# A change to a kernel

A Trainium2 kernel in raw Bass. Each change is traced through the code before it is run; then its result is given, and at the end why.

## The inputs

From the reference program:

~~~python
D_MODEL = 1024
BATCH = 1
SEQ = 1024
DEPTH = 1
ATT_HEAD_DIM = 64
ATT_HEADS_PER_GROUP = 8
ATT_GROUPS = ((128, 1), (512, 4), (2048, 16))
ATT_N_HEADS = ATT_HEADS_PER_GROUP * len(ATT_GROUPS)
ATT_WIDTH = ATT_N_HEADS * ATT_HEAD_DIM
ATT_OUT_WIDTH = ATT_HEADS_PER_GROUP * ATT_HEAD_DIM
ATT_BLOCK = 128
ROPE_THETA = 500000.0
ROPE_DIM = ATT_HEAD_DIM // 4
HGRN_EXPAND = 128
HGRN_HEADS = D_MODEL // HGRN_EXPAND
HGRN_KEY_DIM = HGRN_EXPAND
HGRN_VAL_DIM = D_MODEL // HGRN_HEADS
HGRN_WIDTH = HGRN_HEADS * HGRN_KEY_DIM
HGRN_V_WIDTH = HGRN_HEADS * HGRN_VAL_DIM
HGRN_CHUNK = 64
N_BRANCH = 2
MIX_IN_WIDTH = 3 * ATT_WIDTH + 2 * HGRN_WIDTH + 2 * HGRN_V_WIDTH + N_BRANCH * D_MODEL
D_FF = 2816
PLE_DIM = 256
ALPHA = (2 * DEPTH) ** 0.25
BETA = (8 * DEPTH) ** -0.25
LN_EPS = 1e-5
RMS_EPS = 1e-6
kernel_name = "hybrid_dilated_attn_hgrn2_macaron_deepnorm"
_drawn_inputs = setup_inputs
def setup_inputs(seed: int = 0) -> dict:
    key = jax.random.key(seed)
    ks = jax.random.split(key, 24)
    f32 = jnp.float32
    def nrm(k, shape, scale):
        return jax.random.normal(k, shape, f32) * scale
    def gain(k, shape):
        return 1.0 + 0.05 * jax.random.normal(k, shape, f32)
    def bias(k, shape):
        return 0.02 * jax.random.normal(k, shape, f32)
    x = jax.random.normal(ks[0], (BATCH, SEQ, D_MODEL), f32)
    p = jax.random.normal(ks[1], (DEPTH, BATCH, SEQ, PLE_DIM), f32)
    start = jax.random.randint(ks[2], (BATCH, 1), 0, 4096, dtype=jnp.int32)
    positions = start + jnp.arange(SEQ, dtype=jnp.int32)[None, :]
    return {
        "x": x,
        "p": p,
        "positions": positions,
        "ffn1_w_in": nrm(ks[3], (DEPTH, D_MODEL, 2 * D_FF), D_MODEL ** -0.5),
        "ffn1_w_out": nrm(ks[4], (DEPTH, D_FF, D_MODEL), BETA * D_FF ** -0.5),
        "ln1_g": gain(ks[5], (DEPTH, D_MODEL)),
        "ln1_b": bias(ks[6], (DEPTH, D_MODEL)),
        "w_mix_in": nrm(ks[7], (DEPTH, D_MODEL, MIX_IN_WIDTH), D_MODEL ** -0.5),
        "hgrn_lb_logits": nrm(ks[8], (DEPTH + 1, HGRN_WIDTH), 0.5),
        "hgrn_norm_g": gain(ks[9], (DEPTH, HGRN_V_WIDTH)),
        "w_proj_attn": nrm(ks[10], (DEPTH, ATT_OUT_WIDTH, D_MODEL), ATT_OUT_WIDTH ** -0.5),
        "w_proj_hgrn": nrm(ks[11], (DEPTH, HGRN_V_WIDTH, D_MODEL), HGRN_V_WIDTH ** -0.5),
        "w_mix_out": nrm(ks[12], (DEPTH, D_MODEL, D_MODEL), BETA * D_MODEL ** -0.5),
        "ln2_g": gain(ks[13], (DEPTH, D_MODEL)),
        "ln2_b": bias(ks[14], (DEPTH, D_MODEL)),
        "ffn2_w_in": nrm(ks[15], (DEPTH, D_MODEL, 2 * D_FF), D_MODEL ** -0.5),
        "ffn2_w_out": nrm(ks[16], (DEPTH, D_FF, D_MODEL), BETA * D_FF ** -0.5),
        "ln3_g": gain(ks[17], (DEPTH, D_MODEL)),
        "ln3_b": bias(ks[18], (DEPTH, D_MODEL)),
        "ple_w_proj": nrm(ks[19], (DEPTH, PLE_DIM, D_MODEL), BETA * PLE_DIM ** -0.5),
        "ple_w_gate": nrm(ks[20], (DEPTH, D_MODEL, D_MODEL), D_MODEL ** -0.5),
    }
def setup_inputs(seed=0):
    import zlib
    import numpy as np
    out = dict(_drawn_inputs(seed))
    spreads = {}
    factors = {'hgrn_lb_logits': 6.108, 'hgrn_norm_g': 7.347, 'ln2_b': 2.962, 'ln3_b': 3.028}
    for name, (base, spread) in spreads.items():
        noise = np.random.default_rng([zlib.crc32(name.encode()), seed]).standard_normal(out[name].shape)
        drawn = base * np.exp(spread * noise) if base else spread * noise
        out[name] = __import__('jax').numpy.asarray(drawn.astype(out[name].dtype))
    for name, factor in factors.items():
        out[name] = (out[name] * factor).astype(out[name].dtype)
    return out
~~~

## The kernel

This version passes the check below. Parts that the changes do not touch are left out, as marked.

~~~python
import math
import numpy as np
import concourse.bass as bass
from concourse import mybir
from contextlib import ExitStack
F32 = mybir.dt.float32
F32R = mybir.dt.float32r
I32 = mybir.dt.int32
U8 = mybir.dt.uint8
ACT = mybir.ActivationFunctionType
ALU = mybir.AluOpType
P = 128
SEQ = 1024
DM = 1024
HALF = 512
KT = DM // P
TT = SEQ // P
D_FF = 2816
FT = D_FF // P
FFN_STEPS = FT // 2
ALPHA = 2.0 ** 0.25
LN_EPS = 1e-5
# ... lines 23 to 25 left out
DH = 64
ROPE_DIM = 16
ROPE_THETA = 500000.0
ATT_SCALE = DH ** -0.5
HEADS = 8
# ... lines 31 to 49 left out
SLOTS = 4
FFN_SLOT = [0, 1, 2, 0, 3, 2]
class Step:
    def __init__(self, sem):
        self.sem, self.count = sem, 0
    def after(self, eng, instruction):
        self.count += 1
        instruction.then_inc(self.sem, 1)
        eng.wait_ge(self.sem, self.count)
class Weights:
    def __init__(self, nc, ctx, dram):
        self.dram = dram
        self.raw = ctx.enter_context(nc.sbuf_tensor("w_raw", [P, RAW_SLOTS, DM], F32))
        self.hi = ctx.enter_context(nc.sbuf_tensor("w_hi", [P, SLOTS, DM], F32R))
        self.lo = ctx.enter_context(nc.sbuf_tensor("w_lo", [P, SLOTS, DM], F32R))
        self.raw_ready = [ctx.enter_context(nc.semaphore(f"w_raw_ready{s}")) for s in range(RAW_SLOTS)]
        self.hi_ready = ctx.enter_context(nc.semaphore("w_hi_ready"))
        self.ready = ctx.enter_context(nc.semaphore("w_ready"))
        self.used = ctx.enter_context(nc.semaphore("w_used"))
    def load(self, sp, base, j, i=0, per=0):
        u = base + j + per * i
        sp.wait_ge(self.ready, u + 1)
        sp.dma_start(self.raw[:, j % 2, :], self.dram[u, :, :]).then_inc(self.raw_ready[j % 2], 16)
    def split_hi(self, act, slot, base, j, i=0, per=0, reuse=3):
        u = base + j + per * i
        act.wait_ge(self.raw_ready[j % 2], 16 * (base // 2 + j // 2 + 1) + 8 * per * i)
        act.wait_ge(self.used, u - reuse + 1 + SLOTS)
        act.activation(self.hi[:, slot, :], self.raw[:, j % 2, :], ACT.Copy).then_inc(self.hi_ready, 1)
    def split_lo(self, dve, slot, base, j, i=0, per=0):
        u = base + j + per * i
# ... lines 80 to 85 stand in the diff
    def past_waits(self, eng):
        eng.sem_inc(self.passed[eng.engine], 1)
def product(pe, out, pairs, start=True, stop=True):
    n = len(pairs)
    for x, (s_hi, s_lo, m_hi, m_lo) in enumerate(pairs):
        pe.matmul(out, s_hi, m_hi, start=start and x == 0, stop=False)
# ... lines 92 to 115 stand in the diff
        def sb(n, shape, dt=F32):
            return ctx.enter_context(nc.sbuf_tensor(f"{name}_{n}", shape, dt))
        def sem(n):
            return ctx.enter_context(nc.semaphore(f"{name}_{n}"))
        acc = K.acc
        silu = sb("silu", [P, 2, HALF])
# ... lines 122 to 167 stand in the diff
                    for h in range(2):
                        n = 2 * f + h
                        act.wait_ge(g_mul, 4 * i + n + 3)
                        act.activation(g_hi[:, f, h * HALF:(h + 1) * HALF], g[:, h, :], ACT.Copy).then_inc(g_high, 1)
# ... lines 172 to 175 left out
                W.split_hi(act, FFN_SLOT[4], base, 4, i, 6)
                silus(1)
                W.split_hi(act, FFN_SLOT[5], base, 5, i, 6)
# ... lines 179 to 210 stand in the diff
                        dve.tensor_tensor(g_lo[:, f, h * HALF:(h + 1) * HALF], g[:, h, :],
                                          g_hi[:, f, h * HALF:(h + 1) * HALF].bitcast(F32),
                                          ALU.subtract).then_inc(g_ready, 1)
# ... lines 214 to 216 left out
                W.split_lo(dve, FFN_SLOT[4], base, 4, i, 6)
                W.split_lo(dve, FFN_SLOT[5], base, 5, i, 6)
# ... lines 219 to 239 stand in the diff
                        W.wait(pe, base, j, i, 6)
# ... lines 241 to 345 stand in the diff
JOB_POS = [5, 6, 7, 8, 8, 9, 10, 10]
NEG = -3.0e38
# ... lines 348 to 353 left out
        first = dj // 2 + 4 * P * (dj % 2)
# ... lines 355 to 383 left out
def attention_block(nc, K):
    W, ps, hT_hi, hT_lo, ident = K.W, K.ps, K.hT_hi, K.hT_lo, K.ident
    USE = score_uses()
    N_USE = len(USE)
    base = ATT_BASE
    with ExitStack() as ctx:
        def sb(n, shape, dt=F32):
            return ctx.enter_context(nc.sbuf_tensor(f"att_{n}", shape, dt))
        def sem(n):
            return ctx.enter_context(nc.semaphore(f"att_{n}"))
        qT = [sb(f"qT{s}", [P, SEQ]) for s in range(2)]
        kT = [sb(f"kT{s}", [P, SEQ]) for s in range(2)]
        V = [sb(f"V{s}", [P, JOBS, P]) for s in range(2)]
# ... lines 397 to 418 left out
        pv_done, out_free = sem("pv_done"), sem("out_free")
# ... lines 420 to 423 left out
        MERGE_STEPS = 11
        block = ctx.enter_context(nc.Block())
# ... lines 426 to 732 left out
def hgrn_block(nc, K):
    W, ps, hT_hi, hT_lo, ident = K.W, K.ps, K.hT_hi, K.hT_lo, K.ident
    MAIN, LEVEL, TURN, OUT, MEAN = (0, 1), (2, 3), 4, (5, 6), 7
    with ExitStack() as ctx:
        def sb(n, shape, dt=F32):
            return ctx.enter_context(nc.sbuf_tensor(f"hg_{n}", shape, dt))
        def sem(n):
            return ctx.enter_context(nc.semaphore(f"hg_{n}"))
# ... lines 741 to 752 left out
        norm_g, mean_w, eps = sb("norm_g", [P, HEADS]), sb("mean_w", [P, P]), sb("eps", [P, 1])
        setup, loaded, lb_ready, lb_expd = Step(sem("setup")), sem("loaded"), sem("lb_ready"), sem("lb_expd")
# ... lines 755 to 759 left out
        gated, stored = sem("gated"), sem("stored")
        gate_stored = [sem(f"gate_stored{h}") for h in range(2)]
        block = ctx.enter_context(nc.Block())
# ... lines 763 to 791 left out
            def store(n):
                sp.wait_ge(gated, 2 * n + 2)
                sp.dma_start(K.hgrn_scratch[n, :, :], o[:, :]).then_inc(stored, 16)
# ... lines 795 to 1125 left out
    half = ROPE_DIM // 2
# ... lines 1127 to 1129 left out
        for part, sign in ((0, -1.0), (1, 1.0)):
# ... lines 1131 to 1144 left out
MERGE_STEPS = KT // 2
def merge_block(nc, K):
    W, ps, hT_hi, hT_lo = K.W, K.ps, K.hT_hi, K.hT_lo
    base = MERGE_BASE
    with ExitStack() as ctx:
        def sb(n, shape, dt=F32):
            return ctx.enter_context(nc.sbuf_tensor(f"mg_{n}", shape, dt))
        def sem(n):
            return ctx.enter_context(nc.semaphore(f"mg_{n}"))
        acc = K.acc
# ... lines 1155 to 1157 left out
        in_ready = [sem(f"in_ready{x}") for x in range(2)]
        acc_ready, in_high, in_split = sem("acc_ready"), sem("in_high"), sem("in_split")
        gate_ready = [sem(f"gate_ready{x}") for x in range(2)]
        gate_sig = sem("gate_sig")
# ... lines 1162 to 1167 stand in the diff
                return hT_hi[:, 2 * x:2 * x + 2, :], hT_lo[:, 2 * x:2 * x + 2, :]
            return aT_hi[:, 2 * x - 8:2 * x - 6, :], aT_lo[:, 2 * x - 8:2 * x - 6, :]
        def two_tiles(dram, x):
            return dram[2 * x:2 * x + 2, :, :].rearrange("k p n -> p k n")
        @block.sync
        def _(sp):
            sp.sem_inc(y_read, 4)
            sp.sem_inc(m_sum, 4)
            for x in range(6):
                src = two_tiles(K.hgrn_scratch, x) if x < 4 else two_tiles(K.att_scratch, x - 4)
                if x >= 2:
                    sp.wait_ge(in_split, x - 1)
                sp.dma_start((m, gate)[x % 2][:, :, :], src).then_inc(in_ready[x % 2], 16)
            sp.dma_start(acc[:, :, :], K.res_scratch).then_inc(acc_ready, 16)
            with sp.Fori(0, MERGE_STEPS // 2) as it:
                for a in range(2):
                    i = 2 * it + a
                    def load_gate(q):
                        sp.wait_ge(*((m_sum, 4 * i + 2 * q + 2) if q < 2 else (y_read, 8 * i + 2 * q + 2)))
                        tile = (KT if q < 2 else 0) + 2 * i + q % 2
# ... lines 1188 to 1200 left out
        def _(act):
# ... lines 1202 to 1204 left out
            with act.Fori(0, MERGE_STEPS // 2) as it:
                for a in range(2):
# ... lines 1207 to 1218 left out
                    for n in range(4):
                        d, h = n // 2, n % 2
                        act.wait_ge(m_sum, 4 * i + n + 5)
# ... lines 1222 to 1234 stand in the diff
                    i = 2 * it + a
# ... lines 1236 to 1242 stand in the diff
                    def merge(d):
                        for h in range(2):
                            n, part = 2 * d + h, slice(h * HALF, (h + 1) * HALF)
                            dve.wait_ge(y_read, 8 * i + n + 9)
                            dve.tensor_tensor(m[:, d, part], m[:, d, part], gate[:, d, part], ALU.add).then_inc(m_sum, 1)
                        for h in range(2):
                            n, part = 2 * d + h, slice(h * HALF, (h + 1) * HALF)
# ... lines 1250 to 1257 left out
                    W.split_lo(dve, 1, base, 5 * a + 4, it, 10)
                    weigh(2)
                    merge(0)
# ... lines 1261 to 1272 stand in the diff
            with pe.Fori(0, MERGE_STEPS // 2) as it:
                for a in range(2):
                    i = 2 * it + a
                    def branch_product(q, stationary, hi, lo, tiles):
                        for h in range(2):
# ... lines 1278 to 1308 stand in the diff
    with ExitStack() as ctx:
        def sb(n, shape, dt=F32):
            return ctx.enter_context(nc.sbuf_tensor(f"ple_{n}", shape, dt))
        def sem(n):
            return ctx.enter_context(nc.semaphore(f"ple_{n}"))
        pT, pT_hi, pT_lo = sb("pT", [P, tiles, SEQ]), sb("pT_hi", [P, tiles, SEQ], F32R), sb("pT_lo", [P, tiles, SEQ], F32R)
        emb, gate = sb("emb", [P, TT, HALF]), sb("gate", [P, TT, HALF])
# ... lines 1316 to 1321 stand in the diff
            sp.dma_start(pT[:, :, :], K.pT_dram.rearrange("k p n -> p k n")).then_inc(p_in, 16)
            for j in range(2, 6):
                W.load(sp, base, j)
            def store(n):
                t, c = n % TT, n // TT
                sp.wait_ge(summed, n + 1)
                sp.dma_start(out[t, :, c * HALF:(c + 1) * HALF], acc[:, t, c * HALF:(c + 1) * HALF]).then_inc(stored, 16)
            for j in range(6, PLE_UNITS):
                W.load(sp, base, j)
# ... lines 1331 to 1336 stand in the diff
            act.activation(pT_hi[:, :, :], pT[:, :, :], ACT.Copy).then_inc(p_high, 1)
            for c in range(2):
                for x in range(5):
                    j = 5 * c + x + 2
                    if j < PLE_UNITS:
# ... lines 1342 to 1356 stand in the diff
            dve.tensor_tensor(pT_lo[:, :, :], pT[:, :, :], pT_hi[:, :, :].bitcast(F32), ALU.subtract).then_inc(p_split, 1)
            for c in range(2):
                for x in range(5):
                    j = 5 * c + x + 2
                    if j < PLE_UNITS:
                        W.split_lo(dve, j % SLOTS, base, j)
                for t in range(TT):
                    n = TT * c + t
# ... lines 1365 to 1370 stand in the diff
        def _(pe):
            pe.wait_ge(p_split, 1)
            for c in range(2):
                for x in range(5):
# ... lines 1375 to 1377 left out
                    hi, lo = (pT_hi, pT_lo) if x == 0 else (hT_hi, hT_lo)
                    for t in range(TT):
                        if x < 2 and j:
                            pe.wait_ge(read, TT * (2 * c + x - 1) + t + 1)
                        last = product(pe, ps[t][:, :], [
# ... lines 1383 to 1395 stand in the diff
        K.W = Weights(nc, ctx, drams["units"])
        K.ps = [ctx.enter_context(nc.psum_tensor(f"bank{b}", [P, HALF], F32)) for b in range(8)]
        K.hT_hi = ctx.enter_context(nc.sbuf_tensor("hT_hi", [P, KT, SEQ], F32R))
        K.hT_lo = ctx.enter_context(nc.sbuf_tensor("hT_lo", [P, KT, SEQ], F32R))
        K.ident = ctx.enter_context(nc.sbuf_tensor("ident", [P, P], F32))
        K.const_ready = ctx.enter_context(nc.semaphore("const_ready"))
        K.passed = {e.engine: ctx.enter_context(nc.semaphore(f"passed_{n}")) for n, e in (("dve", nc.vector), ("pool", nc.gpsimd))}
        K.ident_dram, K.xT_dram, K.x_dram, K.pT_dram = drams["ident"], drams["xT"], drams["x"], drams["pT"]
        K.ln_cols_dram, K.ln_rows_dram = drams["ln_cols"], drams["ln_rows"]
        K.positions_dram, K.rope_cols_dram = drams["positions"], drams["rope_cols"]
        K.mask2_dram, K.mask3_dram = drams["mask2"], drams["mask3"]
# ... lines 1407 to 1412 stand in the diff
        K.hgrn_scratch = scratch("hgrn_scratch", (HEADS, P, SEQ))
        with nc.sbuf_tensor("acc1", [P, TT, DM], F32) as K.acc:
            ffn_block(nc, K, "ffn1", FFN1_BASE, presplit=0, first=True, ln=0, res_out=K.res_scratch)
        attention_block(nc, K)
        hgrn_block(nc, K)
        with nc.sbuf_tensor("acc2", [P, TT, DM], F32) as K.acc:
            merge_block(nc, K)
            ffn_block(nc, K, "ffn2", FFN2_BASE, presplit=1, first=False, ln=2)
            ple_block(nc, K, out)
def kernel(**inputs):
    import numpy as _np
    import concourse.bacc as _bacc
    from concourse import mybir as _mybir
    from concourse.bass_utils import run_bass_kernel_spmd as _run
    given = {n: _np.asarray(a) for n, a in inputs.items()}
    def columns(w, first, n=P):
        return w[:, first:first + n].reshape(-1, P, n).transpose(1, 0, 2).reshape(P, -1)
# ... lines 1430 to 1439 left out
        for step in range(FFN_STEPS):
# ... lines 1441 to 1458 left out
        for part in range(4):
# ... lines 1460 to 1496 left out
~~~

## The check

Each version is built for the chip and then run in the instruction-level simulator with its race detector on. The run must end, and the outputs must be finite and agree with the reference within bounds. A version can fail by a data race, a semaphore race, a deadlock, NaN or inf, wrong values, a read of memory that it has not written, or a refusal by the build. The simulator fills memory that was never written with NaN and refuses most reads of bytes that still belong to an earlier tile. The race detector takes semaphore waits and drains, with what follows from them, as order. Queue order serves between TensorE's matmuls and transposes, except in the row-tile case below; on another engine it does not order a compute instruction's write after an earlier compute instruction's read, whatever the distance. It also counts as data races, when nothing orders them, two engines on one PSUM bank and 32-partition quadrant, reads included; two matmuls from different row tiles of one tiling mode into one bank and quadrant; and two Pool instructions in which different Q7 cores both read or both write the same 16 partitions, the cores being counted from each operand's start partition. A wait on an engine's compute instruction covers its earlier compute instructions. Most reads of SBUF or PSUM bytes last written under another tensor's name are refused, padding included.

## Change 1, to the kernel above

~~~diff
--- before.py
+++ after.py
@@ -80,6 +80,8 @@
         dve.wait_ge(self.hi_ready, u + 1)
         dve.tensor_tensor(self.lo[:, slot, :], self.raw[:, j % 2, :], self.hi[:, slot, :].bitcast(F32),
                           ALU.subtract).then_inc(self.ready, 1)
+    def done(self, eng, base, j, i=0, per=0):
+        eng.wait_ge(self.used, base + j + per * i + 1 + SLOTS)
     def wait(self, pe, base, j, i=0, per=0):
         pe.wait_ge(self.ready, base + j + per * i + 1 + RAW_SLOTS)
 class Core:
@@ -92,24 +94,176 @@
         pe.matmul(out, s_hi, m_lo, start=False, stop=False)
         last = pe.matmul(out, s_lo, m_hi, start=False, stop=stop and x == n - 1)
     return last
-def out_product(pe, K, slots, hi, lo, ready, free, done, i):
+def out_product(pe, K, slots, hi, lo, ready, free, done, step):
     W = K.W
     for t in range(0, TT, 2):
         for f in range(2):
             if t in (0, TT // 2):
-                pe.wait_ge(ready, 4 * i + 2 * f + (1 if t == 0 else 2))
+                pe.wait_ge(ready, 4 * step + 2 * f + (1 if t == 0 else 2))
             for tt in (t, t + 1):
                 for c in range(2):
                     bank = K.ps[4 + 2 * (tt % 2) + c][:, :]
                     if f == 0:
-                        pe.wait_ge(free, 16 * i + 2 * tt + c + 1)
+                        pe.wait_ge(free, 16 * step + 2 * tt + c + 1)
                     st_hi, st_lo = (x[:, f, tt * P:(tt + 1) * P] for x in (hi, lo))
                     m_hi, m_lo = (w[:, slots[f], c * HALF:(c + 1) * HALF] for w in (W.hi, W.lo))
                     last = product(pe, bank, [(st_hi, st_lo, m_hi, m_lo)], start=(f == 0), stop=(f == 1))
                     if f == 1:
-                        last.then_inc(done, 1)
-    pe.wait_ge(done, 16 * i + 16)
-    pe.sem_inc(W.used, 2)
+                        if (tt, c) == (TT - 1, 1):
+                            last.then_inc(W.used, 2)
+                        else:
+                            last.then_inc(done, 1)
+def add_out(dve, K, done, free, res_ready, step, unit, factor, L=None):
+    for t in range(TT):
+        for c in range(2):
+            if (t, c) == (TT - 1, 1):
+                K.W.done(dve, *unit)
+            else:
+                dve.wait_ge(done, 15 * step + 2 * t + c + 1)
+            if c == 0:
+                dve.wait_ge(res_ready, t + 1)
+            a = K.acc[:, t, c * HALF:(c + 1) * HALF]
+            dve.scalar_tensor_tensor(a, K.ps[4 + 2 * (t % 2) + c][:, :], factor, a, ALU.mult, ALU.add).then_inc(free, 1)
+        if L is not None:
+            if t >= 1:
+                dve.wait_ge(free, 16 * step + 2 * t + 4)
+                L.statistics(dve, t - 1)
+            if t == 5:
+                L.scales(dve, 0)
+            if t == 4:
+                L.moments(dve, 0)
+    if L is not None:
+        dve.wait_ge(free, 16 * step + 2 * TT + 4)
+        L.statistics(dve, TT - 1)
+        L.moments(dve, 1)
+        L.scales(dve, 1)
+        L.columns(dve)
+class Residual:
+    def __init__(self, nc, ctx, K, name, index):
+        self.K, self.index = K, index
+        self.scale = 1.0 if index == 2 else ALPHA
+        self.row = None if index is None else ctx.enter_context(nc.sbuf_tensor(f"{name}_res_row", [P, DM], F32))
+        self.loaded, self.scaled, self.gained, self.ready = (
+            ctx.enter_context(nc.semaphore(f"{name}_res_{n}")) for n in ("loaded", "scaled", "gained", "ready"))
+    def make(self, pool):
+        acc, row = self.K.acc, self.row
+        if self.index is None:
+            for t in range(TT):
+                pool.tensor_scalar(acc[:, t, :], acc[:, t, :], self.scale, None, ALU.mult).then_inc(self.ready, 1)
+            return
+        for r, op in ((0, ALU.mult), (1, ALU.add)):
+            if r:
+                pool.wait_ge(self.gained, TT)
+            pool.dma_start(row[:, :], self.K.ln_rows_dram[self.index, :, r, :].broadcast_to([P, DM])).then_inc(self.loaded, 16)
+            pool.wait_ge(self.loaded, 16 * (r + 1))
+            if self.scale != 1.0:
+                pool.tensor_scalar(row[:, :], row[:, :], self.scale, None, ALU.mult).then_inc(self.scaled, 1)
+                pool.wait_ge(self.scaled, r + 1)
+            for t in range(TT):
+                pool.tensor_tensor(acc[:, t, :], acc[:, t, :], row[:, :], op).then_inc((self.gained, self.ready)[r], 1)
+class LayerNorm:
+    def __init__(self, nc, ctx, K, name, index):
+        def sb(n, shape, dt=F32):
+            return ctx.enter_context(nc.sbuf_tensor(f"{name}_{n}", shape, dt))
+        def sem(n):
+            return ctx.enter_context(nc.semaphore(f"{name}_ln_{n}"))
+        self.K, self.index = K, index
+        self.stats = sb("stats", [P, TT, 2, 6])
+        self.mean_var = sb("mean_var", [P, TT, 2])
+        self.std, self.rstd, self.shift = sb("std", [P, TT]), sb("rstd", [P, TT]), sb("shift", [P, TT])
+        self.eps = sb("eps", [P, 1])
+        self.y = sb("y", [P, 4, HALF])
+        self.cols = sb("cols", [P, 2, KT])
+        self.step = Step(sem("step"))
+        self.loaded, self.var_ready, self.std_ready, self.scale_ready, self.xn_ready = (
+            sem(n) for n in ("loaded", "var_ready", "std_ready", "scale_ready", "xn_ready"))
+        self.turned, self.y_ready, self.high, self.low = (sem(n) for n in ("turned", "y_ready", "high", "low"))
+        self.stored = sem("stored")
+    def loads(self, sp):
+        sp.dma_start(self.cols[:, :, :], self.K.ln_cols_dram[self.index, :, :, :]).then_inc(self.loaded, 16)
+    def store(self, sp, dram):
+        for half in range(2):
+            sp.wait_ge(self.xn_ready, 4 * half + 4)
+            tiles = slice(4 * half, 4 * half + 4)
+            sp.dma_start(dram[:, tiles, :], self.K.acc[:, tiles, :]).then_inc(self.stored, 16)
+        sp.wait_ge(self.stored, 32)
+    def statistics(self, dve, t):
+        if t == 0:
+            dve.memset(self.eps[:, :], LN_EPS)
+        for c in range(2):
+            ins = dve.bn_stats(self.stats[:, t, c, :], self.K.acc[:, t, c * HALF:(c + 1) * HALF])
+        self.step.count += 1
+        ins.then_inc(self.step.sem, 1)
+    def moments(self, dve, half):
+        dve.wait_ge(self.step.sem, self.step.count)
+        for t in range(4 * half, 4 * half + 4):
+            ins = dve.bn_aggr(self.mean_var[:, t, :], self.stats[:, t, :, :].rearrange("p a b -> p (a b)"))
+        ins.then_inc(self.var_ready, 1)
+    def scales(self, dve, half):
+        tiles = slice(4 * half, 4 * half + 4)
+        dve.wait_ge(self.std_ready, half + 1)
+        self.step.after(dve, dve.reciprocal(self.rstd[:, tiles], self.std[:, tiles]))
+        dve.scalar_tensor_tensor(self.shift[:, tiles], self.mean_var[:, tiles, 0], -1.0, self.rstd[:, tiles],
+                                 ALU.mult, ALU.mult).then_inc(self.scale_ready, 1)
+    def part(self, n):
+        return (slice(None), n % KT, slice(n // KT * HALF, (n // KT + 1) * HALF))
+    def low_part(self, eng, n):
+        eng.wait_ge(self.high, n + 1)
+        eng.tensor_tensor(self.K.hT_lo[self.part(n)], self.y[:, n % 4, :], self.K.hT_hi[self.part(n)].bitcast(F32),
+                          ALU.subtract).then_inc(self.low, 1)
+    def columns(self, dve):
+        dve.wait_ge(self.loaded, 16)
+        for n in range(2 * KT):
+            if n >= 4:
+                dve.wait_ge(self.low, n - 3)
+            dve.wait_ge(self.turned, n + 1)
+            k = n % KT
+            dve.tensor_scalar(self.y[:, n % 4, :], self.K.ps[k][:, :], self.cols[:, 0, k:k + 1], self.cols[:, 1, k:k + 1],
+                              ALU.mult, ALU.add).then_inc(self.y_ready, 1)
+            if n % 2 == 0 and n:
+                dve.wait_ge(self.y_ready, n)
+                self.low_part(dve, n - 1)
+        dve.wait_ge(self.y_ready, 2 * KT)
+        self.low_part(dve, 2 * KT - 1)
+    def gpsimd(self, pool):
+        for n in range(0, 2 * KT, 2):
+            pool.wait_ge(self.y_ready, n + 1)
+            self.low_part(pool, n)
+    def scalar(self, act):
+        K = self.K
+        def rows(half):
+            tiles = slice(4 * half, 4 * half + 4)
+            act.wait_ge(self.var_ready, half + 1)
+            act.activation(self.std[:, tiles], self.mean_var[:, tiles, 1], ACT.Sqrt, bias=self.eps[:, :]).then_inc(self.std_ready, 1)
+            act.wait_ge(self.scale_ready, half + 1)
+            for t in range(4 * half, 4 * half + 4):
+                act.activation(K.acc[:, t, :], K.acc[:, t, :], ACT.Identity, bias=self.shift[:, t:t + 1],
+                               scale=self.rstd[:, t:t + 1]).then_inc(self.xn_ready, 1)
+        def highs(first, end):
+            for n in range(first, end):
+                act.wait_ge(self.turned, n + 1)
+                act.activation(K.hT_hi[self.part(n)], K.ps[n % KT][:, :], ACT.Identity, bias=self.cols[:, 1, n % KT:n % KT + 1],
+                               scale=self.cols[:, 0, n % KT:n % KT + 1]).then_inc(self.high, 1)
+        rows(0)
+        act.wait_ge(self.loaded, 16)
+        highs(0, 4)
+        rows(1)
+        highs(4, 2 * KT)
+    def tensor(self, pe, free, end):
+        K = self.K
+        pe.wait_ge(K.const_ready, 16)
+        for n in range(2 * KT):
+            half, k = n // KT, n % KT
+            if k == 0:
+                pe.wait_ge(self.xn_ready, 4 * half + 4)
+            if n == 4:
+                pe.wait_ge(free, end)
+            if half:
+                pe.wait_ge(self.y_ready, k + 1)
+                pe.wait_ge(self.high, k + 1)
+            for t in range(4 * half, 4 * half + 4):
+                last = pe.transpose(K.ps[k][:, (t % 4) * P:(t % 4 + 1) * P], K.acc[:, t, k * P:(k + 1) * P], K.ident[:, :])
+            last.then_inc(self.turned, 1)
 def ffn_block(nc, K, name, base, presplit, first, ln, res_out=None):
     W, ps, hT_hi, hT_lo, ident = K.W, K.ps, K.hT_hi, K.hT_lo, K.ident
     with ExitStack() as ctx:
@@ -122,46 +276,63 @@
         g = sb("g", [P, 2, HALF])
         g_hi = sb("g_hi", [P, 2, SEQ], F32R)
         g_lo = sb("g_lo", [P, 2, SEQ], F32R)
-        stage = sb("stage", [P, 2, SEQ]) if first else None
         a_done, u_done, out_done = sem("a_done"), sem("u_done"), sem("out_done")
         a_silu, g_mul, g_high, g_ready, out_free = sem("a_silu"), sem("g_mul"), sem("g_high"), sem("g_ready"), sem("out_free")
-        in_ready = [sem(f"in_ready{s}") for s in range(2)]
+        in_ready = [sem(f"in_ready{s}") for s in range(4)]
         acc_ready, x_high, x_ready = sem("acc_ready"), sem("x_high"), sem("x_ready")
-        L = LayerNorm(nc, ctx, K, name, ln, res_out)
+        R = Residual(nc, ctx, K, name, None if first else ln - 1)
+        L = LayerNorm(nc, ctx, K, name, ln)
+        side = K.ffn_side[name](nc, ctx, K)
         block = ctx.enter_context(nc.Block())
+        def staged(x):
+            return slice(None), slice(x % 2 * 4, x % 2 * 4 + 4), slice(x // 2 * HALF, (x // 2 + 1) * HALF)
+        def steps(eng, body):
+            with eng.Fori(0, FFN_STEPS - 1) as i:
+                body(i, False)
+            body(FFN_STEPS - 1, True)
         @block.sync
         def _(sp):
             if first:
+                def load_x(x):
+                    _, tiles, tokens = staged(x)
+                    sp.dma_start(acc[staged(x)], K.xT_dram[tiles, :, tokens].rearrange("k p n -> p k n")).then_inc(in_ready[x], 16)
+                W.load(sp, base, 0)
+                load_x(0)
+                load_x(1)
+                W.load(sp, base, 1)
+                load_x(2)
+                load_x(3)
                 sp.dma_start(ident[:, :], K.ident_dram).then_inc(K.const_ready, 16)
-                for k in range(KT):
-                    if k >= 2:
-                        sp.wait_ge(x_ready, k - 1)
-                    sp.dma_start(stage[:, k % 2, :], K.xT_dram[k, :, :]).then_inc(in_ready[k % 2], 16)
-                    if k < 2:
-                        W.load(sp, base, k)
-                sp.dma_start(acc[:, :, :], K.x_dram).then_inc(acc_ready, 16)
             L.loads(sp)
+            side.loads(sp)
             with sp.Fori(0, FFN_STEPS) as i:
                 for j in range(6):
                     W.load(sp, base + 2, j, i, 6)
-            L.stores(sp)
+            if res_out is not None:
+                L.store(sp, res_out)
         @block.scalar
         def _(act):
             if first:
-                for k in range(KT):
-                    act.wait_ge(in_ready[k % 2], 16 * (k // 2 + 1))
-                    act.activation(hT_hi[:, k, :], stage[:, k % 2, :], ACT.Copy).then_inc(x_high, 1)
-                    if k == 1:
-                        W.split_hi(act, 0, base, 0)
-                    if k == 2:
+                W.split_hi(act, 0, base, 0)
+                for x in range(4):
+                    act.wait_ge(in_ready[x], 16)
+                    act.activation(hT_hi[staged(x)], acc[staged(x)], ACT.Copy).then_inc(x_high, 1)
+                    if x == 1:
                         W.split_hi(act, 1, base, 1)
+                act.wait_ge(x_ready, 4)
+                act.dma_start(acc[:, :, :], K.x_dram).then_inc(acc_ready, 16)
             elif presplit == 1:
                 W.split_hi(act, 1, base, 1)
-            with act.Fori(0, FFN_STEPS) as i:
+            def body(i, last):
+                if last:
+                    side.scalar(act)
                 def silus(f):
                     for h in range(2):
                         n = 2 * f + h
-                        act.wait_ge(a_done, 4 * i + n + 1)
+                        if h == 0:
+                            act.wait_ge(a_done, 2 * i + f + 1)
+                        else:
+                            W.done(act, base, 2 * f, i, 6)
                         act.wait_ge(g_mul, 4 * i + n + 1)
                         act.activation(silu[:, h, :], ps[h][:, :], ACT.Silu).then_inc(a_silu, 1)
                 def highs(f):
@@ -179,32 +350,39 @@
                 highs(1)
                 W.split_hi(act, 0, base, 6, i, 6)
                 W.split_hi(act, 1, base, 7, i, 6, reuse=4)
+            steps(act, body)
             L.scalar(act)
+        @block.gpsimd
+        def _(pool):
+            if first:
+                pool.wait_ge(acc_ready, 16)
+            R.make(pool)
+            side.gpsimd(pool)
+            L.gpsimd(pool)
         @block.vector
         def _(dve):
             if first:
                 dve.sem_inc(W.ready, RAW_SLOTS)
-                for k in range(KT):
-                    dve.wait_ge(x_high, k + 1)
-                    dve.tensor_tensor(hT_lo[:, k, :], stage[:, k % 2, :], hT_hi[:, k, :].bitcast(F32),
+                W.split_lo(dve, 0, base, 0)
+                for x in range(4):
+                    dve.wait_ge(x_high, x + 1)
+                    dve.tensor_tensor(hT_lo[staged(x)], acc[staged(x)], hT_hi[staged(x)].bitcast(F32),
                                       ALU.subtract).then_inc(x_ready, 1)
-                    if k == 1:
-                        W.split_lo(dve, 0, base, 0)
-                    if k == 2:
+                    if x == 1:
                         W.split_lo(dve, 1, base, 1)
-                dve.wait_ge(acc_ready, 16)
-                for t in range(TT):
-                    dve.tensor_scalar(acc[:, t, :], acc[:, t, :], ALPHA, None, ALU.mult).then_inc(acc_ready, 1)
-                dve.wait_ge(acc_ready, 16 + TT)
             elif presplit == 1:
                 W.split_lo(dve, 1, base, 1)
+            side.vector(dve)
             dve.sem_inc(g_mul, 2)
             dve.sem_inc(out_free, 4)
-            with dve.Fori(0, FFN_STEPS) as i:
+            def body(i, last):
                 def gates(f):
                     for h in range(2):
                         n = 2 * f + h
-                        dve.wait_ge(u_done, 4 * i + n + 1)
+                        if h == 0:
+                            dve.wait_ge(u_done, 2 * i + f + 1)
+                        else:
+                            W.done(dve, base, 2 * f + 1, i, 6)
                         dve.wait_ge(a_silu, 4 * i + n + 3)
                         dve.tensor_tensor(g[:, h, :], silu[:, h, :], ps[2 + h][:, :], ALU.mult).then_inc(g_mul, 1)
                         dve.wait_ge(g_high, 4 * i + n + 1)
@@ -219,21 +397,14 @@
                 gates(1)
                 W.split_lo(dve, 0, base, 6, i, 6)
                 W.split_lo(dve, 1, base, 7, i, 6)
-                for t in range(TT):
-                    for c in range(2):
-                        dve.wait_ge(out_done, 16 * i + 2 * t + c + 1)
-                        a = acc[:, t, c * HALF:(c + 1) * HALF]
-                        dve.scalar_tensor_tensor(a, ps[4 + 2 * (t % 2) + c][:, :], 0.5, a,
-                                                 ALU.mult, ALU.add).then_inc(out_free, 1)
-            dve.wait_ge(out_free, 16 * FFN_STEPS + 4)
-            L.vector(dve)
+                add_out(dve, K, out_done, out_free, R.ready, i, (base, 5, i, 6), 0.5, L if last else None)
+            steps(dve, body)
         @block.tensor
         def _(pe):
             if first:
                 pe.sem_inc(W.used, SLOTS)
-                pe.wait_ge(x_ready, KT)
             pe.sem_inc(a_silu, 2)
-            with pe.Fori(0, FFN_STEPS) as i:
+            def body(i, last):
                 for f in range(2):
                     for kind in range(2):
                         j = 2 * f + kind
@@ -241,105 +412,25 @@
                         s = FFN_SLOT[j]
                         for h in range(2):
                             n = 2 * f + h
+                            if first and j == 0:
+                                pe.wait_ge(x_ready, 2 * h + 2)
                             pe.wait_ge((a_silu, g_mul)[kind], 4 * i + n + 1)
-                            last = product(pe, ps[2 * kind + h][:, :], [
+                            ins = product(pe, ps[2 * kind + h][:, :], [
                                 (W.hi[:, s, k * P:(k + 1) * P], W.lo[:, s, k * P:(k + 1) * P],
                                  hT_hi[:, k, h * HALF:(h + 1) * HALF], hT_lo[:, k, h * HALF:(h + 1) * HALF])
                                 for k in range(KT)])
-                            last.then_inc((a_done, u_done)[kind], 1)
-                        pe.wait_ge((a_done, u_done)[kind], 4 * i + 2 * f + 2)
-                        pe.sem_inc(W.used, 1)
+                            ins.then_inc(W.used if h else (a_done, u_done)[kind], 1)
                 W.wait(pe, base, 4, i, 6)
                 W.wait(pe, base, 5, i, 6)
                 out_product(pe, K, FFN_SLOT[4:], g_hi, g_lo, g_ready, out_free, out_done, i)
-            L.tensor(pe)
-class LayerNorm:
-    def __init__(self, nc, ctx, K, name, index, res_out):
-        def sb(n, shape, dt=F32):
-            return ctx.enter_context(nc.sbuf_tensor(f"{name}_{n}", shape, dt))
-        def sem(n):
-            return ctx.enter_context(nc.semaphore(f"{name}_ln_{n}"))
-        self.K, self.index, self.res_out = K, index, res_out
-        self.scale = ALPHA if index < 2 else 1.0
-        self.stats = sb("stats", [P, TT, 2, 6])
-        self.mean_var = sb("mean_var", [P, TT, 2])
-        self.std = sb("std", [P, TT])
-        self.rstd = sb("rstd", [P, TT])
-        self.eps = sb("eps", [P, 1])
-        self.xn = sb("xn", [P, 4, DM])
-        self.y = sb("y", [P, 2, HALF])
-        self.cols = sb("cols", [P, 2, KT])
-        self.rows = sb("rows", [P, 2, DM])
-        self.step = Step(sem("step"))
-        self.loaded, self.var_ready, self.std_ready, self.xn_ready = sem("loaded"), sem("var_ready"), sem("std_ready"), sem("xn_ready")
-        self.turned, self.y_ready, self.high, self.res_ready, self.stored = sem("turned"), sem("y_ready"), sem("high"), sem("res_ready"), sem("stored")
+            steps(pe, body)
+            L.tensor(pe, out_free, 16 * FFN_STEPS + 4)
+class NoSide:
+    def __init__(self, nc, ctx, K):
+        pass
     def loads(self, sp):
-        sp.dma_start(self.cols[:, :, :], self.K.ln_cols_dram[self.index, :, :, :]).then_inc(self.loaded, 16)
-        sp.dma_start(self.rows[:, :, :], self.K.ln_rows_dram[self.index, :, :, :].broadcast_to([P, 2, DM])).then_inc(self.loaded, 16)
-    def stores(self, sp):
-        if self.res_out is not None:
-            sp.wait_ge(self.res_ready, TT)
-            sp.dma_start(self.res_out, self.K.acc[:, :, :]).then_inc(self.stored, 16)
-            sp.wait_ge(self.stored, 16)
-    def vector(self, dve):
-        acc, step, K = self.K.acc, self.step, self.K
-        dve.memset(self.eps[:, :], LN_EPS)
-        for half in range(2):
-            tiles = range(4 * half, 4 * half + 4)
-            for t in tiles:
-                for c in range(2):
-                    ins = dve.bn_stats(self.stats[:, t, c, :], acc[:, t, c * HALF:(c + 1) * HALF])
-            step.after(dve, ins)
-            for t in tiles:
-                ins = dve.bn_aggr(self.mean_var[:, t, :], self.stats[:, t, :, :].rearrange("p a b -> p (a b)"))
-            ins.then_inc(self.var_ready, 1)
-        for half in range(2):
-            dve.wait_ge(self.std_ready, half + 1)
-            tiles = range(4 * half, 4 * half + 4)
-            step.after(dve, dve.reciprocal(self.rstd[:, 4 * half:4 * half + 4], self.std[:, 4 * half:4 * half + 4]))
-            if half == 1:
-                dve.wait_ge(self.turned, KT)
-            for t in tiles:
-                dve.tensor_scalar(self.xn[:, t % 4, :], acc[:, t, :], self.mean_var[:, t, 0:1], self.rstd[:, t:t + 1],
-                                  ALU.subtract, ALU.mult).then_inc(self.xn_ready, 1)
-            dve.wait_ge(self.loaded, 32)
-            for k in range(KT):
-                n = KT * half + k
-                if n >= 2:
-                    dve.wait_ge(self.high, n - 1)
-                dve.wait_ge(self.turned, n + 1)
-                dve.tensor_scalar(self.y[:, n % 2, :], K.ps[k][:, :], self.cols[:, 0, k:k + 1], self.cols[:, 1, k:k + 1],
-                                  ALU.mult, ALU.add).then_inc(self.y_ready, 1)
-                dve.wait_ge(self.high, n + 1)
-                part = slice(half * HALF, (half + 1) * HALF)
-                dve.tensor_tensor(K.hT_lo[:, k, part], self.y[:, n % 2, :], K.hT_hi[:, k, part].bitcast(F32), ALU.subtract)
-            for t in tiles:
-                step.after(dve, dve.scalar_tensor_tensor(acc[:, t, :], self.xn[:, t % 4, :], self.scale, self.rows[:, 0, :],
-                                                         ALU.mult, ALU.mult))
-                dve.scalar_tensor_tensor(acc[:, t, :], self.rows[:, 1, :], self.scale, acc[:, t, :],
-                                         ALU.mult, ALU.add).then_inc(self.res_ready, 1)
-        dve.wait_ge(self.res_ready, TT)
-    def scalar(self, act):
-        K = self.K
-        for half in range(2):
-            act.wait_ge(self.var_ready, half + 1)
-            tiles = slice(4 * half, 4 * half + 4)
-            act.activation(self.std[:, tiles], self.mean_var[:, tiles, 1], ACT.Sqrt, bias=self.eps[:, :]).then_inc(self.std_ready, 1)
-        for n in range(2 * KT):
-            act.wait_ge(self.y_ready, n + 1)
-            half, k = n // KT, n % KT
-            act.activation(K.hT_hi[:, k, half * HALF:(half + 1) * HALF], self.y[:, n % 2, :], ACT.Copy).then_inc(self.high, 1)
-    def tensor(self, pe):
-        K = self.K
-        pe.wait_ge(K.const_ready, 16)
-        for half in range(2):
-            pe.wait_ge(self.xn_ready, 4 * half + 4)
-            for k in range(KT):
-                if half:
-                    pe.wait_ge(self.y_ready, k + 1)
-                for t in range(4):
-                    last = pe.transpose(K.ps[k][:, t * P:(t + 1) * P], self.xn[:, t, k * P:(k + 1) * P], K.ident[:, :])
-                last.then_inc(self.turned, 1)
+        pass
+    scalar = vector = gpsimd = loads
 JOBS = 8
 MAIN_BANKS, SCORE_BANKS, TURN_BANK, OUT_BANKS = (0, 1, 2), (3, 4), 5, (6, 7)
 POSITIONS = 24
@@ -1162,6 +1253,7 @@
         y_done, y_read = sem("y_done"), sem("y_read")
         m_sum, m_high, m_ready = sem("m_sum"), sem("m_high"), sem("m_ready")
         out_done, out_free = sem("out_done"), sem("out_free")
+        R = Residual(nc, ctx, K, "mg", 0)
         block = ctx.enter_context(nc.Block())
         def branch(x):
             if x < 4:
@@ -1222,13 +1314,16 @@
                         part = slice(h * HALF, (h + 1) * HALF)
                         act.activation(m_hi[:, d, part], m[:, d, part], ACT.Copy).then_inc(m_high, 1)
                     W.split_hi(act, 0, base, 5 * a + 5, it, 10)
+        @block.gpsimd
+        def _(pool):
+            pool.wait_ge(acc_ready, 16)
+            R.make(pool)
         @block.vector
         def _(dve):
             for x in range(6):
                 dve.wait_ge(in_high, x + 1)
                 hi, lo = branch(x)
                 dve.tensor_tensor(lo, (m, gate)[x % 2][:, :, :], hi.bitcast(F32), ALU.subtract).then_inc(in_split, 1)
-            dve.wait_ge(acc_ready, 16)
             dve.sem_inc(out_free, 4)
             with dve.Fori(0, MERGE_STEPS // 2) as it:
                 for a in range(2):
@@ -1236,7 +1331,10 @@
                     def weigh(q):
                         for h in range(2):
                             part = slice(h * HALF, (h + 1) * HALF)
-                            dve.wait_ge(y_done, 8 * i + 2 * q + h + 1)
+                            if h and q != 2:
+                                W.done(dve, base, 5 * a + min(q, 2), it, 10)
+                            else:
+                                dve.wait_ge(y_done, 5 * i + (1, 2, 3, 5)[q] + h)
                             dve.wait_ge(gate_sig, 4 * i + q + 1)
                             g = gate[:, q % 2, part]
                             dve.tensor_tensor(m[:, q, part] if q < 2 else g, g, ps[2 * (q % 2) + h][:, :], ALU.mult).then_inc(y_read, 1)
@@ -1261,12 +1359,7 @@
                     weigh(3)
                     merge(1)
                     W.split_lo(dve, 0, base, 5 * a + 5, it, 10)
-                    for n in range(2 * TT):
-                        t, c = n // 2, n % 2
-                        dve.wait_ge(out_done, 16 * i + n + 1)
-                        part = acc[:, t, c * HALF:(c + 1) * HALF]
-                        dve.tensor_tensor(part, ps[4 + 2 * (t % 2) + c][:, :], part, ALU.add).then_inc(out_free, 1)
-            dve.wait_ge(out_free, 16 * MERGE_STEPS + 4)
+                    add_out(dve, K, out_done, out_free, R.ready, i, (base, 5 * a + 4, it, 10), 1.0)
         @block.tensor
         def _(pe):
             pe.wait_ge(in_split, 4)
@@ -1278,31 +1371,40 @@
                             part = slice(h * HALF, (h + 1) * HALF)
                             pe.wait_ge(y_read, 8 * i + 2 * q + h + 1)
                             product(pe, ps[2 * (q % 2) + h][:, :], [
-                                (*stationary(k), hi[:, k, part], lo[:, k, part]) for k in range(tiles)]).then_inc(y_done, 1)
+                                (*stationary(k), hi[:, k, part], lo[:, k, part]) for k in range(tiles)])\
+                                .then_inc(W.used if h and q != 2 else y_done, 1)
                     def columns(slot, first=0):
                         return lambda k: (W.hi[:, slot, first + k * P:first + (k + 1) * P], W.lo[:, slot, first + k * P:first + (k + 1) * P])
                     for q in range(2):
                         W.wait(pe, base, 5 * a + q, it, 10)
                         branch_product(q, columns(MERGE_SLOT[q]), hT_hi, hT_lo, KT)
-                        pe.wait_ge(y_done, 8 * i + 2 * q + 2)
-                        pe.sem_inc(W.used, 1)
                     W.wait(pe, base, 5 * a + 2, it, 10)
                     if a == 0:
                         pe.wait_ge(in_split, 6)
                     for q in (2, 3):
                         branch_product(q, columns(MERGE_SLOT[2], (q - 2) * PAIRS * P), aT_hi, aT_lo, PAIRS)
-                    pe.wait_ge(y_done, 8 * i + 8)
-                    pe.sem_inc(W.used, 1)
                     W.wait(pe, base, 5 * a + 3, it, 10)
                     W.wait(pe, base, 5 * a + 4, it, 10)
                     out_product(pe, K, MERGE_SLOT[3:], m_hi, m_lo, m_ready, out_free, out_done, i)
     with ExitStack() as ctx:
-        L = LayerNorm(nc, ctx, K, "ln2", 1, None)
+        L = LayerNorm(nc, ctx, K, "ln2", 1)
         block = ctx.enter_context(nc.Block())
         block.sync(L.loads)
         block.scalar(L.scalar)
-        block.vector(L.vector)
-        block.tensor(L.tensor)
+        block.gpsimd(L.gpsimd)
+        @block.vector
+        def _(dve):
+            for half in range(2):
+                for t in range(4 * half, 4 * half + 4):
+                    L.statistics(dve, t)
+                L.moments(dve, half)
+                if half:
+                    L.scales(dve, 0)
+            L.scales(dve, 1)
+            L.columns(dve)
+        @block.tensor
+        def _(pe):
+            L.tensor(pe, L.xn_ready, 1)
 def ple_block(nc, K, out):
     W, ps, hT_hi, hT_lo, acc = K.W, K.ps, K.hT_hi, K.hT_lo, K.acc
     base, tiles = PLE_BASE, PLE_DIM // P
@@ -1316,6 +1418,7 @@
         p_in, p_high, p_split = sem("p_in"), sem("p_high"), sem("p_split")
         done, read = sem("done"), sem("read")
         scaled, summed, stored = sem("scaled"), sem("summed"), sem("stored")
+        R = Residual(nc, ctx, K, "ple", 2)
         block = ctx.enter_context(nc.Block())
         @block.sync
         def _(sp):
@@ -1331,6 +1434,11 @@
             for n in range(2 * TT):
                 store(n)
             sp.wait_ge(stored, 16 * 2 * TT)
+        def bank_done(eng, c, x, t):
+            if t == TT - 1:
+                W.done(eng, base, 5 * c + x)
+            else:
+                eng.wait_ge(done, (TT - 1) * (2 * c + (x == 4)) + t + 1)
         @block.scalar
         def _(act):
             act.wait_ge(p_in, 16)
@@ -1342,15 +1450,16 @@
                         W.split_hi(act, j % SLOTS, base, j, reuse=4)
                     if x == 0:
                         for t in range(TT):
-                            act.wait_ge(done, 16 * c + t + 1)
+                            bank_done(act, c, 0, t)
                             if c:
                                 act.wait_ge(scaled, t + 1)
                             act.activation(emb[:, t, :], ps[t][:, :], ACT.Copy).then_inc(read, 1)
                 for t in range(TT):
-                    act.wait_ge(done, 16 * c + TT + t + 1)
+                    bank_done(act, c, 4, t)
                     if c:
                         act.wait_ge(summed, t + 1)
                     act.activation(gate[:, t, :], ps[t][:, :], ACT.Sigmoid).then_inc(read, 1)
+        block.gpsimd(R.make)
         @block.vector
         def _(dve):
             dve.wait_ge(p_high, 1)
@@ -1365,6 +1474,7 @@
                     dve.wait_ge(read, 16 * c + TT + t + 1)
                     dve.tensor_tensor(gate[:, t, :], gate[:, t, :], emb[:, t, :], ALU.mult).then_inc(scaled, 1)
                     dve.wait_ge(scaled, n + 1)
+                    dve.wait_ge(R.ready, t + 1)
                     part = acc[:, t, c * HALF:(c + 1) * HALF]
                     dve.tensor_tensor(part, part, gate[:, t, :], ALU.add).then_inc(summed, 1)
         @block.tensor
@@ -1383,13 +1493,10 @@
                             (hi[:, k, t * P:(t + 1) * P], lo[:, k, t * P:(t + 1) * P],
                              W.hi[:, s, (k % 2) * HALF:(k % 2 + 1) * HALF], W.lo[:, s, (k % 2) * HALF:(k % 2 + 1) * HALF])
                             for k in ((0, 1) if x == 0 else (2 * x - 2, 2 * x - 1))], start=(x < 2), stop=(x in (0, 4)))
-                        if x in (0, 4):
+                        if t == TT - 1:
+                            last.then_inc(W.used, 1)
+                        elif x in (0, 4):
                             last.then_inc(done, 1)
-                        elif t == TT - 1:
-                            last.then_inc(W.used, 1)
-                    if x in (0, 4):
-                        pe.wait_ge(done, TT * (2 * c + (x == 4)) + TT)
-                        pe.sem_inc(W.used, 1)
 def decoder_layer(nc, drams, out):
     with ExitStack() as ctx:
         K = Core()
@@ -1407,6 +1514,7 @@
         K.level_masks_dram, K.lb_logits_dram, K.norm_g_dram = drams["level_masks"], drams["lb_logits"], drams["norm_g"]
         def scratch(name, shape):
             return nc.dram_tensor(name, shape, F32, kind="Internal").ap()
+        K.ffn_side = {"ffn1": NoSide, "ffn2": NoSide}
         K.res_scratch = scratch("res_scratch", (P, TT, DM))
         K.gates_scratch = scratch("gates_scratch", (2 * KT, P, SEQ))
         K.att_scratch = scratch("att_scratch", (PAIRS, P, SEQ))
~~~

### Trace

1. The diff, hunk by hunk.
 - `Weights.done` is new: a wait on `used`.
 - `out_product`/`add_out`: the last matmul increments `W.used` by 2, the other 15 increment `done`; banks 4-7, `free`, `R.ready`.
 - `Residual`: Pool scales `acc`, through `row`.
 - `LayerNorm` is rewritten: `acc` is normalised in place by ACT; `y` has 4 slots; `low` is new; DVE, ACT and Pool share the column work; banks 0-7.
 - FFN setup: x is staged through `acc`, with four `in_ready` semaphores; the loops become `steps`.
 - FFN `a_done`/`u_done` count only h=0; h=1 goes to `W.used`.
 - `NoSide` is a stub.
 - Merge: `y_done` counts 5 per step; Pool block; `add_out`; ln2 block.
 - PLE: `done` counts 7 of 8 banks; `R.ready`.
 - `ffn_side` is added.

2. Staging. `staged(0)` and `staged(1)` cover token half 0, tiles 0-3 and 4-7; 2 and 3 cover half 1. PE waits `x_ready, 2 * h + 2`, so 2 for h=0 and 4 for h=1, which match. Could the x DMA overwrite `acc` while it is read? ACT waits `x_ready, 4` first. DVE's subtracts each waited on `x_high`, so both readers have finished. Pool then waits `acc_ready, 16`. This closes.

3. Start-up deadlock? ACT does `split_hi` 0, x=0, x=1, `split_hi` 1; DVE does `split_lo` 0, x=0, x=1, `split_lo` 1. SP's `load` 1 needs `ready` >= 2, given by `sem_inc(W.ready, RAW_SLOTS)`. No cycle.

4. `used` counts in the FFN. It starts at 4 with base 0. After j=0 of step i it is 6i+5, and `W.done(act, base, 0, i, 6)` asks for 6i+5. After j=3 it is 6i+8. The final matmul gives 6i+10, and `done` for unit 5 asks 6i+5+1+4 = 6i+10. In step 10 ACT's `split_hi` for j=6 and j=7 both ask base+68, which four finished products give, so ACT reaches `L.scalar` without the output product. `a_done` asks 2i+f+1 with two increments per step. These agree. The increment of 2 on a matmul is unusual: the Trainium skill's overview gives compute semaphores an increment of 1 as a rule. Nothing printed shows the builder refusing 2, so it remains a small risk.

5. `done` in `out_product`: 15 per step, index 2t+c, waited as 15·step+2t+c+1. First trip (0,0) gives 1, (7,0) gives 15; step 10 starts at 151. The order of f=1 products is tt ascending, c ascending. PE's removed final wait protected `g_hi`. Its next writer follows `u_done` or `g_mul` of the next step, and the TensorE page states that matmuls complete in program order. Closed.

6. Last FFN step in `add_out`. At t=1, `free` >= 16·10+2+4 = 166 means tile 0 is complete, and `statistics(0)` follows. At t=4, `moments(0)` waits for four statistics. At t=5, `scales(0)` waits `std_ready` 1, which ACT supplies in `rows(0)`. Nothing there depends on later DVE work. ACT's in-place `Identity` on tiles 0-3 follows `scale_ready`, a later DVE instruction than the reads of those tiles. PE's n=0..3 transposes write banks 0-3. ACT's silu reads precede `xn_ready` in ACT's queue, and DVE's gate reads precede `scale_ready`. n=4 waits for all of `free`. Closed.

7. Banks read by both ACT `highs` and DVE `columns`. Do they meet in one bank? For n=0..3, DVE passes `scales(1)`, which waits `std_ready` 2. ACT gives that after `highs(0, 4)`, so ACT's reads come first. That part closes.

8. For n=4, ACT waits `turned` >= 5 after `rows(1)` and reads `K.ps[4]`. DVE waits `low` >= 1 and `turned` >= 5 and reads `K.ps[4]`. DVE's own `low_part(3)`, needing `high` >= 4, comes only after its column 4, and nothing asks for `high` >= 5 before that read. ACT does not wait on `y_ready`. So the two reads of bank 4, all quadrants, are unordered. The PSUM page states that reads against reads on one bank and quadrant collide. The same shape recurs at n=5 and onwards, for example n=12. This is a data race.

9. `low`, by whom is it raised? `low_part(pool, n)` for the even parts and `low_part(dve, n - 1)` for the odd parts both end `.then_inc(self.low, 1)`. DVE waits `dve.wait_ge(self.low, n - 3)` from n=4. At n=2 DVE issues `low_part(dve, 1)`, which needs `high` >= 2. At n=4 the wait asks `low` >= 1, meant to say that Pool's `low_part(0)` has read `y[:, 0, :]`. DVE's own increment for n=1 meets it just as well, with Pool still on n=0. Does another line order Pool's part 0 before it? Pool needs only `y_ready` >= 1 and `high` >= 1, and DVE waits on no other Pool semaphore here. So different increments can meet the wait, and column 4 may overwrite slot 0 under Pool's read. At n=6 the wait asks 3 while parts 0, 1, 2, 3 are raised by two engines, so the fault continues.

10. Which comes first? All of this is in ffn1. DVE meets `wait_ge(self.low, 1)` before column 4's instruction. ACT reaches bank 4 only after four 1024-wide activations of `rows(1)`, started when `scales(1)` completes, so the second read of bank 4 probably comes later. The two-engine increments on `low` begin even earlier, at parts 0 and 1. The `y` overwrite is the consequence of the same wait.

11. Merge: `y_done` per step is q0 h0 = 1, q1 h0 = 2, q2 h0 = 3, q2 h1 = 4, q3 h0 = 5, matching `(1, 2, 3, 5)[q] + h`. The other three increments go to `W.used` and are waited as units 5a, 5a+1, 5a+2. Pool's `R.make` waits `acc_ready`; `gained` >= 8 guards the reload of `row`. Closed.

12. PLE: `done` counts 7 per group; c=1, x=4, t=6 asks 7·3+7 = 28, the total. t=7 uses `W.done`. `R.ready` orders Pool before DVE's sum. Closed. Pool's operands are all in SBUF, so no PSUM rule is broken there.

13. Weighing: two certain faults stand in the first layer norm. The wait on `low`, which Pool and DVE both raise without order, is met first, then the unordered ACT and DVE reads of bank 4. The forecast is a semaphore race; a data race is the alternative report, with a small chance that the matmul increment of 2 is refused beforehand.

Verdict before the run: it fails with a semaphore race (chance of passing: 5 in 100).

### Result

The version failed with a semaphore race.

~~~text
SemaphoreRace: DVE (I-641) waits for semaphore $136 ffn1_ln_low >= 1, which can be met by Pool (I-327) (incremented it to 1) and also by DVE (I-637) (incremented it to 2): on hardware the wait may pass after either.
~~~

## Trying a fix

Step 9 found it: ffn1_ln_low >= 1 at I-641 is column 4's wait, Pool's I-327 is part 0, DVE's I-637 part 1. A repair must count each engine separately. Step 8's unordered bank reads need an ACT-to-DVE wait too.

~~~diff
--- before.py
+++ after.py
@@ -178,5 +178,6 @@
         self.loaded, self.var_ready, self.std_ready, self.scale_ready, self.xn_ready = (
             sem(n) for n in ("loaded", "var_ready", "std_ready", "scale_ready", "xn_ready"))
-        self.turned, self.y_ready, self.high, self.low = (sem(n) for n in ("turned", "y_ready", "high", "low"))
+        self.turned, self.y_ready, self.high = (sem(n) for n in ("turned", "y_ready", "high"))
+        self.low = [sem(f"low{e}") for e in range(2)]
         self.stored = sem("stored")
     def loads(self, sp):
@@ -211,11 +212,12 @@
         eng.wait_ge(self.high, n + 1)
         eng.tensor_tensor(self.K.hT_lo[self.part(n)], self.y[:, n % 4, :], self.K.hT_hi[self.part(n)].bitcast(F32),
-                          ALU.subtract).then_inc(self.low, 1)
+                          ALU.subtract).then_inc(self.low[n % 2], 1)
     def columns(self, dve):
         dve.wait_ge(self.loaded, 16)
         for n in range(2 * KT):
             if n >= 4:
-                dve.wait_ge(self.low, n - 3)
+                dve.wait_ge(self.low[n % 2], n // 2 - 1)
             dve.wait_ge(self.turned, n + 1)
+            dve.wait_ge(self.high, n + 1)
             k = n % KT
             dve.tensor_scalar(self.y[:, n % 4, :], self.K.ps[k][:, :], self.cols[:, 0, k:k + 1], self.cols[:, 1, k:k + 1],
~~~

Column n now waits for part n - 4 by its own engine's count, n // 2 - 1: 1 at columns 4 and 5, 6 at column 15, where part 11 was issued at column 12. The wait on `high` puts ACT's bank read first, and ACT's highs need no later column of the same half, so no cycle appears. One semaphore is added per layer norm. A pass is likely; the remaining risk is a fault hidden behind the first report. Chance of passing: 77 in 100.

The patched version stopped with an error in the simulator.

~~~text
RuntimeError: Attempt to wait on semaphore #138 ple_p_split but uncleared and last updated by ffn1_ln_stored
~~~

### A second try, on top of the first

The run stops at a new fault and shows nothing against the first cause; that patch added one semaphore per layer norm and so made this fault worse. Number #138 was raised as ffn1_ln_stored and now carries ple_p_split. ffn1 creates ln_stored last, so it frees it first; likely freed numbers are handed out again, uncleared, once fresh ones run out. On that reading p_split and the nine after it in ple have none: done, read, scaled, summed, stored and four of `Residual`. The change alone adds 23, the first patch three. Ten must be saved. Thirteen are created but never used: three of ffn1's `Residual`, seven staging ones of ffn2, ln_stored in ln2 and ffn2, ple's res_scaled. Dropping these leaves every wait as it is.

~~~diff
--- before.py
+++ after.py
@@ -144,6 +144,10 @@
         self.scale = 1.0 if index == 2 else ALPHA
         self.row = None if index is None else ctx.enter_context(nc.sbuf_tensor(f"{name}_res_row", [P, DM], F32))
-        self.loaded, self.scaled, self.gained, self.ready = (
-            ctx.enter_context(nc.semaphore(f"{name}_res_{n}")) for n in ("loaded", "scaled", "gained", "ready"))
+        def sem(n, needed):
+            return ctx.enter_context(nc.semaphore(f"{name}_res_{n}")) if needed else None
+        rows = index is not None
+        self.loaded, self.gained = sem("loaded", rows), sem("gained", rows)
+        self.scaled = sem("scaled", rows and self.scale != 1.0)
+        self.ready = sem("ready", True)
     def make(self, pool):
         acc, row = self.K.acc, self.row
@@ -180,5 +184,5 @@
         self.turned, self.y_ready, self.high = (sem(n) for n in ("turned", "y_ready", "high"))
         self.low = [sem(f"low{e}") for e in range(2)]
-        self.stored = sem("stored")
+        self.stored = sem("stored") if index == 0 else None
     def loads(self, sp):
         sp.dma_start(self.cols[:, :, :], self.K.ln_cols_dram[self.index, :, :, :]).then_inc(self.loaded, 16)
@@ -281,6 +285,6 @@
         a_done, u_done, out_done = sem("a_done"), sem("u_done"), sem("out_done")
         a_silu, g_mul, g_high, g_ready, out_free = sem("a_silu"), sem("g_mul"), sem("g_high"), sem("g_ready"), sem("out_free")
-        in_ready = [sem(f"in_ready{s}") for s in range(4)]
-        acc_ready, x_high, x_ready = sem("acc_ready"), sem("x_high"), sem("x_ready")
+        in_ready = [sem(f"in_ready{s}") for s in range(4 if first else 0)]
+        acc_ready, x_high, x_ready = (sem(n) if first else None for n in ("acc_ready", "x_high", "x_ready"))
         R = Residual(nc, ctx, K, name, None if first else ln - 1)
         L = LayerNorm(nc, ctx, K, name, ln)
~~~

Thirteen saved against ten missing leaves ple with fresh numbers and three to spare. The dropped semaphores are touched only under `first`, after the early return of `make`, under `scale != 1.0` or in `store`, which only ffn1 calls, so no printed line meets a missing one. The weak point is the count, since the order in which numbers are handed out is inferred from one message. A race that this stop hid is also possible. Chance of passing: 77 in 100.

The patched version passed the check.

The pass confirms both patches together; the patched version was not run on a chip. They cure the fault. No run tested the `high` wait alone; for columns 0 to 3 `std_ready` already ordered the two reads of a bank. The ten missing semaphores and the three to spare stay inferred: the pass shows that thirteen suffice, not how many were short. Many lines of the attention and HGRN blocks are left out, so the kernel's total cannot be counted from the print. The first try said that a repair must count each engine separately; ordering one engine's increments after those that the wait counts would also serve.

## Why change 1 failed

The deciding rule is the check's own: an increment that a wait does not count, but that could meet it in place of one that it counts, must be ordered after the wait or after the increments that it counts. Here DVE's increment for part 1 comes before the wait in DVE's own queue, and nothing orders it after Pool's for part 0, so either could meet the wait. Before the change DVE alone computed the low parts, and `wait_ge(self.high, n - 1)` counted ACT's increments only; ACT read `y`, so DVE alone read the banks.

The second run showed another rule: a wait on a semaphore number last raised under another name and not cleared is refused. The two increments of 16 in `store` leave 32 there, so a wait for 1 would prove nothing about `pT_lo`.

A chip could meet the first fault too (not run): the wait can pass on DVE's increment while Pool still reads slot 0, and `hT_lo` could then come out wrong. The code alone shows that.

The trace in hindsight. The forecast was right, and step 9 decided it. Recounted, `6i+10`, 68, 151, 166, 5 and 28 all agree.

The build accepted the matmul increment of 2, which settles step 4's doubt. Step 3 rested on `RAW_SLOTS`, whose value is left out. Step 5 was wrong about what PE's removed wait protected: it held back `pe.sem_inc(W.used, 2)` and so guarded the weight slots, which the last matmul's own increment now does; `g_hi` was already guarded by the next step's `u_done` and `g_mul`.

Step 8's second fault was never reported by a run. It is unordered in the code, and the PSUM page counts such reads as a collision; the patched version orders DVE's read behind ACT's through `high`.

The trace did not count semaphores. Step 1 named only some of the new ones, leaving out `scale_ready` and most of those of `Residual`, and no step asked whether the numbers would suffice down to `ple_block`, and the first try's forecast named its added semaphore without that total.

To carry over. When work guarded by one counting semaphore is divided between two engines, check for each wait whether an increment of the other engine can meet it without being ordered after the wait or after the increments that it counts; if one can, a count of n no longer says which parts are finished. Count the semaphores of the whole kernel when a change adds some.
